# A change to a kernel

A Trainium2 kernel in Tile. Each change is traced through the code before it is run; then its result is given, and at the end why.

## The reference

~~~python
import math
import jax, jax.numpy as jnp
from jax import lax
import numpy as np
D_MODEL = 1024
BATCH = 1
SEQ = 1024
DEPTH = 2
CHUNK = 64
N_A = DEPTH // 2
N_B = DEPTH - N_A
GMLP_BLOCK = 128
GATE_DIM = 2 * D_MODEL
A_GROUPS = 8
A_GROUP_DIM = GATE_DIM // A_GROUPS
B_HEADS = 8
QK_NOPE = 128
QK_ROPE = 64
V_HEAD = 128
Q_LORA = 384
KV_LORA = 256
ROPE_THETA = 10000.0
Q_BLOCK = 128
D_FF = 4 * D_MODEL
EPS = 1e-6
kernel_name = "yoco_gmlp_mla_sqrelu_trunk"
def rmsnorm(x, g):
    xf = x.astype(jnp.float32)
    y = xf * lax.rsqrt(jnp.mean(xf * xf, axis=-1, keepdims=True) + EPS)
    return (y * g.astype(jnp.float32)).astype(x.dtype)
def layernorm(x, g, b):
    xf = x.astype(jnp.float32)
    mu = jnp.mean(xf, axis=-1, keepdims=True)
    var = jnp.mean(jnp.square(xf - mu), axis=-1, keepdims=True)
    y = (xf - mu) * lax.rsqrt(var + EPS)
    return (y * g.astype(jnp.float32) + b.astype(jnp.float32)).astype(x.dtype)
def rope_angles(positions):
    inv_freq = ROPE_THETA ** (-jnp.arange(0, QK_ROPE, 2, dtype=jnp.float32) / QK_ROPE)
    return positions.astype(jnp.float32)[..., None] * inv_freq
def apply_rope(x, ang):
    xf = x.astype(jnp.float32)
    x1, x2 = jnp.split(xf, 2, axis=-1)
    c, s = jnp.cos(ang), jnp.sin(ang)
    return jnp.concatenate([x1 * c - x2 * s, x2 * c + x1 * s], axis=-1).astype(x.dtype)
def chunk_mask(q_idx, k_idx):
    return (k_idx[None, :] // CHUNK) <= (q_idx[:, None] // CHUNK)
def gmlp_mixer(hn, w_in, ln_g, ln_b, w_s, b_s, w_out):
    B, S, _ = hn.shape
    z = jax.nn.gelu(hn @ w_in, approximate=False)
    u, v = jnp.split(z, 2, axis=-1)
    v = layernorm(v, ln_g, ln_b)
    nb = S // GMLP_BLOCK
    vb = v.reshape(B, nb, GMLP_BLOCK, A_GROUPS, A_GROUP_DIM)
    idx = jnp.arange(GMLP_BLOCK)
    ws = jnp.where(chunk_mask(idx, idx)[None], w_s, jnp.zeros_like(w_s))
    sv = jnp.einsum('gij,bnjgc->bnigc', ws, vb) + b_s.T[None, None, :, :, None]
    return (u * sv.reshape(B, S, GATE_DIM)) @ w_out
def shared_latent_kv(h, positions, src_g, w_kv_a, kv_a_g, w_kv_b):
    B, S, _ = h.shape
    hn = rmsnorm(h, src_g)
    ckv = hn @ w_kv_a
    c_kv, k_pe = ckv[..., :KV_LORA], ckv[..., KV_LORA:]
    c_kv = rmsnorm(c_kv, kv_a_g)
    kv = (c_kv @ w_kv_b).reshape(B, S, B_HEADS, QK_NOPE + V_HEAD)
    k_nope, v = kv[..., :QK_NOPE], kv[..., QK_NOPE:]
    k_pe = apply_rope(k_pe, rope_angles(positions))
    return k_nope, k_pe, v
def chunk_causal_mla_attention(q_nope, q_pe, k_nope, k_pe, v):
    B, S, H, _ = q_nope.shape
    nb = S // Q_BLOCK
    qn = q_nope.reshape(B, nb, Q_BLOCK, H, QK_NOPE).transpose(1, 0, 2, 3, 4)
    qp = q_pe.reshape(B, nb, Q_BLOCK, H, QK_ROPE).transpose(1, 0, 2, 3, 4)
    k_idx = jnp.arange(S)
    scale = (QK_NOPE + QK_ROPE) ** -0.5
    def one_block(args):
        qn_b, qp_b, i = args
        s = (jnp.einsum('bqhd,bkhd->bhqk', qn_b, k_nope).astype(jnp.float32)
             + jnp.einsum('bqhd,bkd->bhqk', qp_b, k_pe).astype(jnp.float32)) * scale
        q_idx = i * Q_BLOCK + jnp.arange(Q_BLOCK)
        s = jnp.where(chunk_mask(q_idx, k_idx)[None, None], s, jnp.finfo(jnp.float32).min)
        p = jax.nn.softmax(s, axis=-1).astype(v.dtype)
        return jnp.einsum('bhqk,bkhd->bqhd', p, v)
    out = lax.map(one_block, (qn, qp, jnp.arange(nb)))
    return out.transpose(1, 0, 2, 3, 4).reshape(B, S, H, V_HEAD)
def mla_mixer(hn, kv, positions, w_q_a, q_g, w_q_b, w_o):
    B, S, _ = hn.shape
    k_nope, k_pe, v = kv
    cq = rmsnorm(hn @ w_q_a, q_g)
    q = (cq @ w_q_b).reshape(B, S, B_HEADS, QK_NOPE + QK_ROPE)
    q_nope = q[..., :QK_NOPE]
    q_pe = apply_rope(q[..., QK_NOPE:], rope_angles(positions)[:, :, None, :])
    o = chunk_causal_mla_attention(q_nope, q_pe, k_nope, k_pe, v)
    return o.reshape(B, S, B_HEADS * V_HEAD) @ w_o
def sq_relu_mlp(hn, w1, w2):
    return jnp.square(jax.nn.relu(hn @ w1)) @ w2
def setup_inputs(seed: int = 0) -> dict:
    key = jax.random.key(seed)
    ks = jax.random.split(key, 24)
    def nrm(k, shape, fan_in, mult=1.0):
        return jax.random.normal(k, shape, jnp.float32) * (mult * fan_in ** -0.5)
    def gain(k, shape):
        return 1.0 + 0.05 * jax.random.normal(k, shape, jnp.float32)
    x = jax.random.normal(ks[0], (BATCH, SEQ, D_MODEL), jnp.float32)
    offset = jax.random.randint(ks[1], (BATCH, 1), 0, 4096, dtype=jnp.int32)
    positions = offset + jnp.arange(SEQ, dtype=jnp.int32)[None, :]
    return {
        "x": x,
        "positions": positions,
        "norm_mix_g": gain(ks[2], (DEPTH, D_MODEL)),
        "norm_mlp_g": gain(ks[3], (DEPTH, D_MODEL)),
        "a_w_in": nrm(ks[4], (N_A, D_MODEL, 2 * GATE_DIM), D_MODEL),
        "a_ln_v_g": gain(ks[5], (N_A, GATE_DIM)),
        "a_ln_v_b": 0.02 * jax.random.normal(ks[6], (N_A, GATE_DIM), jnp.float32),
        "a_w_s": nrm(ks[7], (N_A, A_GROUPS, GMLP_BLOCK, GMLP_BLOCK), GMLP_BLOCK, 0.5),
        "a_b_s": 1.0 + 0.1 * jax.random.normal(ks[8], (N_A, A_GROUPS, GMLP_BLOCK), jnp.float32),
        "a_w_out": nrm(ks[9], (N_A, GATE_DIM, D_MODEL), GATE_DIM),
        "b_w_q_a": nrm(ks[10], (N_B, D_MODEL, Q_LORA), D_MODEL),
        "b_q_norm_g": gain(ks[11], (N_B, Q_LORA)),
        "b_w_q_b": nrm(ks[12], (N_B, Q_LORA, B_HEADS * (QK_NOPE + QK_ROPE)), Q_LORA),
        "b_w_o": nrm(ks[13], (N_B, B_HEADS * V_HEAD, D_MODEL), B_HEADS * V_HEAD),
        "kv_src_norm_g": gain(ks[14], (D_MODEL,)),
        "kv_w_a": nrm(ks[15], (D_MODEL, KV_LORA + QK_ROPE), D_MODEL),
        "kv_a_norm_g": gain(ks[16], (KV_LORA,)),
        "kv_w_b": nrm(ks[17], (KV_LORA, B_HEADS * (QK_NOPE + V_HEAD)), KV_LORA),
        "mlp_w1": nrm(ks[18], (DEPTH, D_MODEL, D_FF), D_MODEL),
        "mlp_w2": nrm(ks[19], (DEPTH, D_FF, D_MODEL), D_FF, 0.5),
        "final_norm_g": gain(ks[20], (D_MODEL,)),
    }
def reference(x, positions, norm_mix_g, norm_mlp_g, a_w_in, a_ln_v_g, a_ln_v_b, a_w_s,
              a_b_s, a_w_out, b_w_q_a, b_q_norm_g, b_w_q_b, b_w_o, kv_src_norm_g, kv_w_a,
              kv_a_norm_g, kv_w_b, mlp_w1, mlp_w2, final_norm_g):
    h = x
    kv = None
    for l in range(DEPTH):
        hn = rmsnorm(h, norm_mix_g[l])
        if l < N_A:
            h = h + gmlp_mixer(hn, a_w_in[l], a_ln_v_g[l], a_ln_v_b[l], a_w_s[l],
                               a_b_s[l], a_w_out[l])
        else:
            j = l - N_A
            h = h + mla_mixer(hn, kv, positions, b_w_q_a[j], b_q_norm_g[j], b_w_q_b[j], b_w_o[j])
        h = h + sq_relu_mlp(rmsnorm(h, norm_mlp_g[l]), mlp_w1[l], mlp_w2[l])
        if l == N_A - 1:
            kv = shared_latent_kv(h, positions, kv_src_norm_g, kv_w_a, kv_a_norm_g, kv_w_b)
    return rmsnorm(h, final_norm_g)
_drawn_inputs = setup_inputs
def setup_inputs(seed=0):
    import zlib
    import numpy as np
    out = dict(_drawn_inputs(seed))
    spreads = {}
    factors = {'a_ln_v_g': 4.544,
     'a_ln_v_b': 8.0,
     'b_q_norm_g': 8.0,
     'kv_src_norm_g': 5.178,
     'kv_a_norm_g': 5.189}
    for name, (base, spread) in spreads.items():
        noise = np.random.default_rng([zlib.crc32(name.encode()), seed]).standard_normal(out[name].shape)
        drawn = base * np.exp(spread * noise) if base else spread * noise
        out[name] = __import__('jax').numpy.asarray(drawn.astype(out[name].dtype))
    for name, factor in factors.items():
        out[name] = (out[name] * factor).astype(out[name].dtype)
    return out
~~~

## The kernel

This version passes the check below. Parts that the changes do not touch are left out, as marked.

~~~python
import math
from contextlib import ExitStack
import concourse.bass as bass
import concourse.tile as tile
from concourse import mybir
from concourse.masks import make_identity
from concourse._compat import with_exitstack
F32 = mybir.dt.float32
F32R = mybir.dt.float32r
I32 = mybir.dt.int32
BF16 = mybir.dt.bfloat16
AF = mybir.ActivationFunctionType
# ... lines 13 to 15 left out
DRAM = bass.MemoryType.DRAM
P = 128
S = 1024
D = 1024
NT = S // P
# ... lines 21 to 38 left out
N_ST = 4
# ... lines 40 to 46 left out
    for _ in range(n):
# ... lines 48 to 54 left out
def trunk_kernel(ctx: ExitStack, tc: tile.TileContext, ins, out):
# ... lines 56 to 60 left out
    stp = ctx.enter_context(tc.tile_pool(name="stp", bufs=N_ST))
    t2p = ctx.enter_context(tc.tile_pool(name="t2p", bufs=N_T2))
    dpool = ctx.enter_context(tc.tile_pool(name="dpool", bufs=1, space=DRAM))
    psp = ctx.enter_context(tc.tile_pool(name="psp", bufs=8, space=PSUM))
    uid = [0]
    def nm(s):
        uid[0] += 1
        return f"{s}{uid[0]}"
    def slot(shape, dt, name):
        return act.tile(shape, dt, tag="s", name=nm(name))
    def wslot(shape, dt, name):
        return wp.tile(shape, dt, tag="w", name=nm(name))
    def t2(shape, name, dt=F32):
        return t2p.tile(shape, dt, tag="t2", name=nm(name))
    def ps(name):
        return psp.tile([P, 512], F32, tag="ps", name=nm(name))
    def flat(ap):
        return ap.rearrange("p a b -> p (a b)")
# ... lines 79 to 87 left out
    rows = [
# ... lines 89 to 92 left out
        ("qn", ins["b_q_norm_g"][0], 3), ("kvn", ins["kv_a_norm_g"], 2),
    ]
    nrow = sum(n for _, _, n in rows)
# ... lines 96 to 101 left out
    def load_gains(part):
        grow = t2([nrow, P], "grow")
        n0 = n1 = gcol[part[0][0]]
        for name, ap, n in part:
            nc.scalar.dma_start(grow[n1 - n0:n1 - n0 + n, :], ap.rearrange("(r p) -> r p", p=P))
            n1 += n
        gps = ps("gps")
        nc.tensor.transpose(gps[:, :n1 - n0], grow[:n1 - n0], ident[:n1 - n0, :n1 - n0])
# ... lines 110 to 116 stand in the diff
    load_gains(rows[:1])
    def gain(name, k):
        c = gcol[name] + k
        return gT[:, c:c + 1]
    def rsqrt(dst, src, mult, n):
        xx = cpool.tile([P, 8], F32, tag="rs_x", bufs=2, name=nm("rsx"))[:, :n]
        ii = cpool.tile([P, 8], I32, tag="rs_i", bufs=2, name=nm("rsi"))[:, :n]
        aa = cpool.tile([P, 8], F32, tag="rs_a", bufs=2, name=nm("rsa"))[:, :n]
        yy = cpool.tile([P, 8], F32, tag="rs_y", bufs=2, name=nm("rsy"))[:, :n]
        nc.vector.tensor_scalar(xx, src, mult, EPS, op0=ALU.mult, op1=ALU.add)
        nc.vector.tensor_scalar(ii, xx.bitcast(I32), 1, None, op0=ALU.logical_shift_right)
        nc.vector.tensor_scalar(yy.bitcast(I32), ii, -1.0, float(0x5F3759DF), op0=ALU.mult, op1=ALU.add)
        for it in range(3):
            nc.vector.scalar_tensor_tensor(aa, yy, -0.5, xx, op0=ALU.mult, op1=ALU.mult)
            nc.vector.tensor_tensor(aa, aa, yy, op=ALU.mult)
            nc.vector.scalar_tensor_tensor(dst if it == 2 else yy, aa, 1.5, yy, op0=ALU.add, op1=ALU.mult)
# ... lines 133 to 138 left out
    def bcast_rows(dst, col, j):
        pp = ps("bcp")
        for t in range(4):
            dg = cpool.tile([P, P], F32, tag="dg", bufs=2, name=nm("dg"))
            nc.scalar.mul(dg, ident, col[:, 4 * j + t:4 * j + t + 1])
            nc.tensor.matmul(pp[:, t * P:(t + 1) * P], lhsT=ones, rhs=dg, start=True, stop=True)
        nc.scalar.copy(dst[:, j * 512:(j + 1) * 512], pp)
    def split(hi, lo, src, eng=nc.vector):
        nc.scalar.copy(hi, src)
        eng.tensor_tensor(lo, src, hi.bitcast(F32), op=ALU.subtract)
    def split_gain(hi, lo, src, g):
        nc.scalar.mul(hi, src, g)
        nc.vector.scalar_tensor_tensor(lo, src, g, hi.bitcast(F32), op0=ALU.mult, op1=ALU.subtract)
# ... lines 152 to 165 stand in the diff
        return w
    newest = [None]
# ... lines 168 to 174 stand in the diff
    def load_rows(src, k_par, csl, pool=None):
        shape = [P, 4, csl.stop - csl.start]
        r = slot(shape, F32, "wr") if pool == "s" else wrp.tile(shape, F32, tag="wr", name=nm("wr"))
        nc.sync.dma_start(r, src[k_par][:, :, csl])
# ... lines 179 to 185 stand in the diff
            self.B, self.X = None, {}
        def __getitem__(self, n):
# ... lines 188 to 208 stand in the diff
        lo, hi = slice(0, P), slice(P, 2 * P)
        a, c = ps("a"), ps("c")
# ... lines 211 to 220 stand in the diff
        nc.scalar.copy(o11, a)
        prod(c, w_piece(S1), X[5], True)
        yield 5
# ... lines 224 to 230 stand in the diff
        nc.scalar.copy(o12, a)
        prod(c, w_piece(S2), X[3], False)
        yield 3
        nc.vector.tensor_tensor(o12, c, o12, op=ALU.add)
        finish(0, 1, o12, False)
        prod(a, w_piece(A21), X[7], False)
        yield 7
        nc.vector.tensor_tensor(o22, a, o22, op=ALU.add)
        finish(1, 1, o22, False)
        b = ps("b")
        prod(b, w_piece(A12), X[2], True)
        yield 2
        nc.vector.tensor_tensor(o11, b, o11, op=ALU.add)
        finish(0, 0, o11, False)
        prod(a, w_piece(A22), X[4], False)
        yield 4
        finish(1, 0, a, True)
    def run(g):
        for _ in g:
            pass
# ... lines 251 to 259 stand in the diff
    def rope_tables():
        import numpy as np
        pos = t2([NT, 2, P], "pos")
        pos_i = pos[:, 0].bitcast(I32)
        nc.sync.dma_start(pos_i, ins["positions"].rearrange("o (t p) -> (o t) p", p=P))
        nc.vector.tensor_copy(pos[:, 1], pos_i)
        pps = ps("pps")
        nc.tensor.transpose(pps[:, :NT], pos[:, 1], ident[:NT, :NT])
        posT = cpool.tile([P, NT], F32, name="posT")
        nc.vector.tensor_copy(posT, pps[:, :NT])
        invf = (THETA ** (-np.arange(0, DR, 2) / float(DR))).astype(np.float32)
        fr = slot([P, 4, NT * NF], F32, "rope_f")
        i2 = slot([P, 4, NT * NF], F32R, "rope_i")
        it, rr = i2[:, 0:2].bitcast(I32), i2[:, 2]
        ang, lo, acc, f = (fr[:, i] for i in range(4))
# ... lines 275 to 282 left out
        hi = rr.bitcast(F32)
        nc.vector.tensor_tensor(lo, ang, hi, op=ALU.subtract)
# ... lines 285 to 301 left out
        nc.vector.tensor_scalar(f, acc, 0.25, None, op0=ALU.add)
        wrap(f)
        yield
        nc.scalar.activation(flat(sinT), acc, AF.Sin, scale=2.0 * math.pi)
        nc.scalar.activation(flat(cosT), f, AF.Sin, scale=2.0 * math.pi)
    def rope(dst, src, t0, nt, nh, eng=nc.vector):
# ... lines 308 to 310 left out
        for (p1, p2, op, d) in ((x1, x2, ALU.subtract, dst[:, :, :, 0:NF]), (x2, x1, ALU.add, dst[:, :, :, NF:DR])):
            tt = t2([P, 2, nt, nh, NF], "rt")
# ... lines 313 to 318 left out
    raw0 = {}
    def x_half(j, xt):
        for i in range(2):
            raw0[i, j] = [slot([P, 2, 512], F32, "xr") for _ in range(2)]
            for pp in range(2):
                for p2 in range(2):
                    k = 2 * (2 * pp + p2) + i
                    pt = ps("xtp")
                    for t in range(4):
                        nc.tensor.transpose(pt[:, t * P:(t + 1) * P], xt[t][:, k * P:(k + 1) * P], ident)
                    if p2 == 0:
                        nc.scalar.copy(raw0[i, j][pp][:, p2], pt)
                    else:
                        nc.vector.tensor_copy(raw0[i, j][pp][:, p2], pt)
    def x_keep(j):
        for i in range(2):
            for pp in range(2):
                nc.sync.dma_start(h_d[0][i, j, pp], raw0[i, j][pp])
    def x_norm(j, xt):
        for t in range(4):
            junk = t2([P, D], "junk", BF16)
            nc.scalar.activation(junk, xt[t], AF.Square, accum_out=ssx[:, 4 * j + t:4 * j + t + 1])
        rsqrt(rx[:, 4 * j:4 * j + 4], ssx[:, 4 * j:4 * j + 4], 1.0 / D, 4)
    w_in = by_parity(ins["a_w_in"][0])
    def in_rows(a, csl):
        r = load_rows(w_in, a, csl)
        g = gT[:, gcol["mix0"] + a:gcol["mix0"] + 8:2].unsqueeze(2).broadcast_to([P, 4, 256])
        nc.gpsimd.tensor_tensor(r, r, g, op=ALU.mult)
        return r
    def v_rows(g2, m, a):
        c0 = GATE + g2 * 512 + m * 256
# ... lines 350 to 368 stand in the diff
        R = R_v if g2 == 0 else {(m, a): v_rows(g2, m, a) for a, m in ((0, 0), (1, 0), (0, 1), (1, 1))}
        def tok_prod(o, src, xq, first):
            w = [wslot([P, 4, 256], F32R, "wv") for _ in range(2)]
            split(w[0], w[1], src)
            for t in range(4):
# ... lines 374 to 380 stand in the diff
            return ap.rearrange("p (a b) -> p a b", b=256)
        def v_out(V, m, j, psum=None):
            for t in range(4):
                src = V[:, t, :] if psum is None else psum[t // 2][:, (t % 2) * 256:(t % 2 + 1) * 256]
                nc.scalar.activation(V[:, t, :], src, AF.Gelu, scale=rx[:, 4 * j + t:4 * j + t + 1])
                nc.vector.bn_stats(stats[:, 4 * j + t, 2 * g2 + m, :], V[:, t, :])
            nc.sync.dma_start(v_d[2 * g2 + m, j], V)
        a = [ps("va") for _ in range(2)]
        tok_prod(a, R[0, 0], X0[1], True)
        V11 = slot([P, 4, 256], F32, "V")
        for q in range(2):
            nc.scalar.copy(V11[:, 2 * q:2 * q + 2], bank(a[q]))
        b = [ps("vb") for _ in range(2)]
# ... lines 394 to 424 stand in the diff
        bcast_rows(rbc, rx, j)
    mv = cpool.tile([P, NT, 2], F32, name="mv")
    for t in range(NT):
        nc.vector.bn_aggr(mv[:, t, :], stats[:, t].rearrange("p g s -> p (g s)"))
    rstd = cpool.tile([P, NT], F32, name="rstd")
    rsqrt(rstd, mv[:, :, 1], 1.0, NT)
    def spatial(g):
        wsb = cpool.tile([P, 2, P], F32, tag="wsb", bufs=2, name=nm("wsb"))
        nc.sync.dma_start(wsb[:, 0], ins["a_w_s"][0, g])
        nc.sync.dma_start(wsb[:, 1], ins["a_b_s"][0, g:g + 1].broadcast_to([P, BLK]))
        nc.vector.memset(wsb[0:CHUNK, 0, CHUNK:BLK], 0.0)
        wps = ps("wsp")
        nc.tensor.transpose(wps[:, 0:P], wsb[:, 0], ident)
        wsT = cpool.tile([P, 2, P], F32R, tag="wsT", bufs=2, name=nm("wsT"))
        split(wsT[:, 0], wsT[:, 1], wps[:, 0:P])
        for part in range(2):
            nc.tensor.matmul(wps[:, P:2 * P], lhsT=onesr, rhs=wsT[:, part], start=part == 0, stop=part == 1)
        B2 = cpool.tile([P, 2, P], F32, tag="B2", bufs=2, name=nm("B2"))
        for m in range(2):
            nc.vector.scalar_tensor_tensor(B2[:, m, :], wps[:, P:2 * P], gain("lnb", 2 * g + m), wsb[:, 1],
                                           op0=ALU.mult, op1=ALU.add)
        return wsT, B2
    spat = [spatial(0)]
    for g in range(GROUPS):
        R = [in_rows(a, slice(g * 256, (g + 1) * 256)) for a in range(2)]
        wsT, B2 = spat.pop(0)
        if g + 1 < GROUPS:
            spat.append(spatial(g + 1))
        V = []
        for j in range(2):
            v = slot([P, 4, 256], F32, "V")
            nc.sync.dma_start(v, v_d[g, j])
            for t in range(4):
# ... lines 458 to 464 stand in the diff
                nc.vector.tensor_tensor(u, src, rbc[:, sl], op=ALU.mult)
            else:
                nc.vector.tensor_tensor(u, u, rbc[:, sl], op=ALU.mult)
            nc.scalar.activation(u, u, AF.Gelu)
            vh = wslot([P, 2, 4, P], F32R, "vh")
            split(vh[:, 0], vh[:, 1], V[j][:, :, m * P:(m + 1) * P], nc.gpsimd)
            sv = t2([P, 4, P], "sv")
            for q in range(2):
                pv = ps("svp")
                for t in range(2):
                    for vi in range(2):
                        nc.tensor.matmul(pv[:, t * 256:(t + 1) * 256], lhsT=vh[:, vi, 2 * q + t, :], rhs=flat(wsT),
                                         start=vi == 0, stop=vi == 1)
                pv = pv.rearrange("p (t w b) -> p t w b", t=2, w=2)
                sq = sv[:, 2 * q:2 * q + 2]
                nc.vector.scalar_tensor_tensor(sq, pv[:, :, 1], gain("lng", 2 * g + m),
                                               B2[:, m, :].unsqueeze(1).broadcast_to([P, 2, P]),
# ... lines 482 to 534 stand in the diff
                        nc.scalar.dma_start(hnext[i, j, m // 2][:, m % 2], hn)
# ... lines 536 to 604 stand in the diff
        if (i, p) == (0, 0):
            nc.scalar.activation(ssq[:, sl], hn, AF.Square)
        else:
            sq = t2([P, 512], "sq")
            nc.scalar.activation(sq, hn, AF.Square)
            nc.gpsimd.tensor_tensor(ssq[:, sl], ssq[:, sl], sq, op=ALU.add)
    def collector(gname):
        ssq = cpool.tile([P, S], F32, tag="ssq", name=nm("ssq"))
        order = {}
        def after(i, j, p, hn, x):
            if gname is None:
                nc.scalar.copy(x, hn)
            else:
                nc.scalar.mul(x, hn, gain(gname, 2 * p + i))
            first = order.setdefault(j, (i, p))
            squares(ssq, *((0, j, 0) if first == (i, p) else (1, j, 1)), hn)
        return ssq, after
    class Factors:
        def __init__(self, ssq):
            self.ssq = ssq
            self.r = cpool.tile([P, NT], F32, tag="r", bufs=1, name=nm("r"))
            self.rb = cpool.tile([P, S], F32, tag="rbc", name=nm("rbc"))
        def sums(self, q):
            rsqrt(self.r[:, 4 * q:4 * q + 4], tok_sums(self.ssq, q, "tsum"), 1.0 / D, 4)
        def bcast(self, q):
            bcast_rows(self.rb, self.r, q)
# ... lines 631 to 643 stand in the diff
                j = b ^ 1
                rj = rb[:, j * 512:(j + 1) * 512]
# ... lines 646 to 652 stand in the diff
            n = [next(g) for g in pair][0]
            with tc.issue_after(newest[0]):
                if n in (1, 6):
                    fac.sums(n // 6)
                if n in (3, 2):
                    fac.bcast(3 - n)
        for g in pair:
# ... lines 660 to 666 stand in the diff
        def __init__(self, wsrc, gname, cols, nlat, gn, tag, place):
            self.cols, self.nlat, self.gn, self.tag = cols, nlat, gn, tag
            self.wt = []
            for k in range(NK):
                r = t2([P, cols], tag + "wr")
                nc.sync.dma_start(r, wsrc[k * P:(k + 1) * P, :])
                w = {"wr": lambda: wrp.tile([P, 2, cols], F32R, tag="wr", name=nm("wl")),
                     "w": lambda: wslot([P, 2, cols], F32R, "wl"),
                     "s": lambda: slot([P, 2, cols], F32R, "wl")}[place[k]]()
                split_gain(w[:, 0], w[:, 1], r, gain(gname, k))
                self.wt.append(w)
            self.ss = cpool.tile([P, NT], F32, name=tag + "ss")
            self.rl = cpool.tile([P, NT], F32, name=tag + "rl")
            self.raw = {}
            self.T = [[None, None] for _ in range(nlat // P)]
        def rows(self, j, then=None):
            cols, nlat = self.cols, self.nlat
            for tt in range(4):
                t = 4 * j + tt
                if tt % 2 == 0:
                    self.raw[t // 2] = slot([P, 2, cols], F32, self.tag + "raw")
# ... lines 688 to 694 stand in the diff
                    then()
                rr = self.raw[t // 2][:, t % 2, :]
                nc.scalar.mul(rr, o, rh[:, t:t + 1])
                junk = t2([P, QL], "junk")
                nc.scalar.activation(junk[:, :nlat], rr[:, :nlat], AF.Square, accum_out=self.ss[:, t:t + 1])
        def normalise(self, j):
            nlat = self.nlat
            rsqrt(self.rl[:, 4 * j:4 * j + 4], self.ss[:, 4 * j:4 * j + 4], 1.0 / nlat, 4)
            for t in range(4 * j, 4 * j + 4):
                rr = self.raw[t // 2][:, t % 2, :nlat]
                nc.vector.tensor_scalar(rr, rr, self.rl[:, t:t + 1], None, op0=ALU.mult)
        def turn(self, j):
            for k in range(self.nlat // P):
                pt = ps("ltp")
                for t in range(4):
                    tb = 4 * j + t
                    nc.tensor.transpose(pt[:, t * P:(t + 1) * P], self.raw[tb // 2][:, tb % 2, k * P:(k + 1) * P], ident)
# ... lines 712 to 726 left out
        for part in range(2):
# ... lines 728 to 734 left out
    class RopeQueries:
        def __init__(self, hh, eng):
            self.eng = eng
            wa, wb = wslot([P, 2, 2, 4 * DR], F32R, "wqp"), wslot([P, 2, 2, 4 * DR], F32R, "wqp")
            self.w = [wa[:, 0], wa[:, 1], wb[:, 0]]
            for k in range(3):
                r = t2([P, 4, DR], "wqr")
                nc.sync.dma_start(r, wqb[:, k, 4 * hh:4 * hh + 4, DN:DN + DR])
                split(self.w[k][:, 0], self.w[k][:, 1], flat(r))
            self.out = [slot([P, S], F32R, "qpe") for _ in range(4)]
# ... lines 745 to 771 left out
        w = stp.tile([shape[0], 2] + shape[1:], F32R, tag="st", name=nm(name))
# ... lines 773 to 812 left out
            w = [stp.tile([P, 3, DN], F32R, tag="st", name=nm("wq")) for _ in range(2)]
# ... lines 814 to 848 left out
    def turn(jp, prob):
        PT = []
        for g in range(jp + 1):
# ... lines 852 to 859 left out
            PT.append(x)
        return PT
    def mix(h, jp, PT):
        vt = vts[h // 2]
        nkb = 2 * jp + 2
        vsl = slice((h % 2) * DV, (h % 2 + 1) * DV)
        po = ps("po")
        for kb in range(nkb):
            q0 = P if kb == nkb - 1 else 0
            c0 = 256 * (kb % 2)
            for ip, (vi, pi) in enumerate(PASSES):
                nc.tensor.matmul(po[:, q0:256], lhsT=vt[kb // 2][:, vi, kb % 2, vsl],
                                 rhs=PT[kb // 2][:, pi, c0:c0 + 256 - q0],
                                 start=(kb == 0 and ip == 0), stop=(kb == nkb - 1 and ip == 2))
        if (h, jp // 2) not in ofs:
            ofs[h, jp // 2] = [t2([P, 512], "of"), 0]
        of = ofs[h, jp // 2]
# ... lines 877 to 883 stand in the diff
    def first_half():
        for i in range(2):
            X2[i, 0] = quarter(raw2[i, 0])
        L["kv"] = Latent(ins["kv_w_a"], "src", KVL + DR, KVL, "kvn", "kv", ["s"] * 8)
    mlp(0, raw1, fac1, h_d[1], h_d[2], after2, raw2, rope_tables(), first_half)
# ... lines 889 to 891 left out
    lq = Latent(ins["b_w_q_a"][0], "mix1", QL, QL, "qn", "q", ["w"] * 4 + ["wr"] * 4)
    kv.rows(0, lambda: factors(0))
    for i in range(2):
        X2[i, 1] = quarter(raw2[i, 1])
    lq.rows(0)
    kx = rope_key(kv.raw, 0)
# ... lines 898 to 905 left out
    wv, wk, wk1 = values_w(0), keys_w(0), keys_w(1)
# ... lines 907 to 912 left out
    kts[0] = project(wk, ckvT, "kt")
# ... lines 914 to 921 left out
    steps = [(h, jp) for h in range(H) for jp in range(NT // 2)]
    prob = {st: [] for st in steps}
    scores(*steps[0], prob[steps[0]], 0)
    scores(*steps[0], prob[steps[0]], 1)
    rq.rotate(1)
    raw3 = {}
# ... lines 928 to 934 stand in the diff
        if n == 28:
            next(w_o)
        if nxt is None:
            next(w_o)
        if at == 3:
            PT = turn(jp, prob.pop((h, jp)))
        if nxt:
            scores(*nxt, prob[nxt], 0)
        if at < 3:
            PT = turn(jp, prob.pop((h, jp)))
        if nxt:
            scores(*nxt, prob[nxt], 1)
        mix(h, jp, PT)
# ... lines 948 to 990 left out
    def after4(i, j, p, hn, x, half=None):
# ... lines 992 to 1036 left out
~~~

## The check

Each version is built for the chip and then run in the instruction-level simulator with its race detector on. The run must end, and the outputs must be finite and agree with the reference within bounds. A version can fail by a data race, a semaphore race, a deadlock, NaN or inf, wrong values, a read of memory that it has not written, or a refusal by the build. The simulator fills memory that was never written with NaN and refuses most reads of bytes that still belong to an earlier tile. Tile gives a tile its slot at its first write; tiles of one tag take their slots in the order in which the code first writes them, while other ready work may be reordered; a deadlock over slots is found when the kernel is built.

## Change 1, to the kernel above

~~~diff
--- before.py
+++ after.py
@@ -110,7 +110,7 @@
         nc.vector.tensor_copy(gT[:, n0:n1], gps[:, :n1 - n0])
     xin = ins["x"].rearrange("o (t p) d -> (o t) p d", p=P)
     xt = []
-    for t in range(4):
+    for t in range(4, NT):
         xx = slot([P, D], F32, "x")
         nc.sync.dma_start(xx, xin[t])
         xt.append(xx)
@@ -152,14 +152,14 @@
     PASSES = ((0, 0), (0, 1), (1, 0))
     def quarter(raw):
         q = []
-        for p in range(4):
-            x = slot([P, 2, 512], F32R, "xq")
-            split(x[:, 0], x[:, 1], raw[p // 2][:, p % 2])
-            q.append(x)
+        for r in raw:
+            x = [slot([P, 2, 512], F32R, "xq") for _ in range(2)]
+            split(flat(x[0]), flat(x[1]), flat(r))
+            q += [[part[:, p] for part in x] for p in range(2)]
         return q
-    def tsum(dst, a, b, op, engines=None):
-        for x, y, z, e in zip(dst, a, b, engines or (nc.vector, nc.vector)):
-            e.tensor_tensor(flat(x), flat(y), flat(z), op=op)
+    def tsum(dst, a, b):
+        for x, y, z in zip(dst, a, b):
+            nc.vector.tensor_tensor(flat(x), flat(y), flat(z), op=ALU.subtract)
     def w_piece(src):
         w = wslot([P, 2, 4, P], F32R, "w")
         split(w[:, 0], w[:, 1], src)
@@ -168,7 +168,7 @@
     def prod(o, w, xq, first):
         for p in range(4):
             for ip, (wi, xi) in enumerate(PASSES):
-                mm = nc.tensor.matmul(o, lhsT=w[:, wi, p, :], rhs=xq[p][:, xi, :],
+                mm = nc.tensor.matmul(o, lhsT=w[:, wi, p, :], rhs=xq[p][xi],
                                       start=first and p == 0 and ip == 0, stop=p == 3 and ip == 2,
                                       skip_group_check=True)
         newest[0] = mm.ins
@@ -179,7 +179,6 @@
         return r
     def by_parity(w):
         return w.rearrange("(p i q) c -> i q p c", i=2, q=P)
-    TENG = (nc.vector, nc.gpsimd)
     class Resident:
         def __init__(self, raw, flip):
             self.raw, self.flip = raw, flip
@@ -188,21 +187,21 @@
             f, raw = self.flip, self.raw
             if n not in self.X:
                 if n in (1, 2, 3):
-                    self.X[n] = quarter(raw[{1: (f, f), 2: (1 - f, f), 3: (1 - f, 1 - f)}[n]])
+                    self.X[n] = quarter(raw[{1: (0, f), 2: (1, f), 3: (1, 1 - f)}[n]])
                     return self.X[n]
                 if self.B is None:
-                    self.B = {(a, b): raw[(a ^ f, b ^ f)] for a in range(2) for b in range(2)}
+                    self.B = {(a, b): raw[(a, b ^ f)] for a in range(2) for b in range(2)}
                 B = self.B
                 if n == 5:
                     T1 = [slot([P, 2, 512], F32, "T1") for _ in range(2)]
-                    tsum(T1, B[0, 1], B[0, 0], ALU.subtract, TENG)
+                    tsum(T1, B[0, 1], B[0, 0])
                     B[0, 0] = T1
                 elif n == 6:
-                    tsum(B[0, 0], B[1, 1], B[0, 0], ALU.subtract, TENG)
+                    tsum(B[0, 0], B[1, 1], B[0, 0])
                 elif n == 7:
-                    tsum(B[0, 1], B[1, 1], B[0, 1], ALU.subtract, TENG)
+                    tsum(B[0, 1], B[1, 1], B[0, 1])
                 elif n == 4:
-                    tsum(B[0, 0], B[1, 0], B[0, 0], ALU.subtract, TENG)
+                    tsum(B[0, 0], B[1, 0], B[0, 0])
                 self.X[n] = quarter(B[0, 1] if n == 7 else B[0, 0])
             return self.X[n]
     def pair_block(X, R, finish):
@@ -211,10 +210,10 @@
         A11, A21, A12, A22 = R[0][:, :, lo], R[0][:, :, hi], R[1][:, :, lo], R[1][:, :, hi]
         w1 = w_piece(A11)
         S1 = stp.tile([P, 4, P], F32, tag="st", name=nm("S1"))
-        nc.gpsimd.tensor_tensor(S1, A21, A22, op=ALU.add)
+        nc.vector.tensor_tensor(S1, A21, A22, op=ALU.add)
         S2 = stp.tile([P, 4, P], F32, tag="st", name=nm("S2"))
-        nc.gpsimd.tensor_tensor(S2, S1, A11, op=ALU.subtract)
-        nc.gpsimd.tensor_tensor(A21, A11, A21, op=ALU.subtract)
+        nc.vector.tensor_tensor(S2, S1, A11, op=ALU.subtract)
+        nc.vector.tensor_tensor(A21, A11, A21, op=ALU.subtract)
         prod(a, w1, X[1], True)
         yield 1
         o11 = t2([P, 512], "o11")
@@ -224,7 +223,7 @@
         o22 = t2([P, 512], "o22")
         nc.scalar.copy(o22, c)
         w6 = w_piece(S2)
-        nc.gpsimd.tensor_tensor(S2, A12, S2, op=ALU.subtract)
+        nc.vector.tensor_tensor(S2, A12, S2, op=ALU.subtract)
         prod(a, w6, X[6], False)
         yield 6
         o12 = t2([P, 512], "o12")
@@ -251,9 +250,37 @@
     def scratch(n, name):
         return dpool.tile([n, 2, 2, 2, P, 2, 512], F32, name=name)
     h_d = [scratch(1, f"h_d{i}")[0] for i in range(4)]
-    y_d = [scratch(4, f"y_d{i}") for i in range(2)]
-    g_d = scratch(2, "g_d")
-    o_d = scratch(1, "o_d")
+    class Seven:
+        def __init__(self, nch, flip, name):
+            self.d = dpool.tile([nch, 7, 2, P, 2, 512], F32, name=name)
+            self.flip = flip
+            self.got = {}
+        def store(self, n, f, t):
+            nc.sync.dma_start(self.d[f // 4, n - 1, f % 4 // 2][:, f % 2], t)
+        def put(self, f, i, j, t):
+            b = j ^ self.flip
+            B = self.got.setdefault(f, {})
+            B[i, b] = t
+            if (i, b) != (0, 1):
+                self.store({(0, 0): 1, (1, 0): 2, (1, 1): 3}[i, b], f, t)
+            def minus(n, x, y, inplace=False):
+                t = x if inplace else t2([P, 512], f"T{n}")
+                nc.vector.tensor_tensor(t, x, y, op=ALU.subtract)
+                self.store(n, f, t)
+                B[n] = t
+            if 7 not in B and (0, 1) in B and (1, 1) in B:
+                minus(7, B[1, 1], B[0, 1])
+            if 5 not in B and 7 in B and (0, 0) in B:
+                minus(5, B[0, 1], B[0, 0], True)
+            if 6 not in B and 5 in B:
+                minus(6, B[1, 1], B[5], True)
+            if 4 not in B and 6 in B and (1, 0) in B:
+                minus(4, B[1, 0], B[6])
+            if 4 in B:
+                del self.got[f]
+    y_q = [Seven(4, 1, f"y_d{i}") for i in range(2)]
+    g_q = Seven(2, 1, "g_d")
+    o_q = Seven(1, 1, "o_d")
     NF = DR // 2
     cosT = cpool.tile([P, NT, NF], F32, name="cosT")
     sinT = cpool.tile([P, NT, NF], F32, name="sinT")
@@ -350,19 +377,19 @@
         return in_rows(a, slice(c0, c0 + 256))
     R_v = {(m, a): v_rows(0, m, a) for a, m in ((0, 0),)}
     xt2 = []
-    for t in range(4, NT):
+    for t in range(4):
         xx = slot([P, D], F32, "x")
         nc.sync.dma_start(xx, xin[t])
         xt2.append(xx)
     R_v.update({(m, a): v_rows(0, m, a) for a, m in ((1, 0), (0, 1), (1, 1))})
-    x_half(0, xt)
-    X0 = Resident(raw0, 0)
+    x_half(1, xt)
+    X0 = Resident(raw0, 1)
     X0[1], X0[2]
+    x_keep(1)
+    x_half(0, xt2)
     x_keep(0)
-    x_half(1, xt2)
-    x_keep(1)
-    x_norm(0, xt)
-    x_norm(1, xt2)
+    x_norm(1, xt)
+    x_norm(0, xt2)
     v_d = dpool.tile([GROUPS, 2, P, 4, 256], F32, name="v_d")
     stats = cpool.tile([P, NT, GROUPS, 6], F32, name="stats")
     for g2 in range(GROUPS // 2):
@@ -374,7 +401,7 @@
                 oo = o[t // 2][:, (t % 2) * 256:(t % 2 + 1) * 256]
                 for p in range(4):
                     for ip, (wi, xi) in enumerate(((0, 0), (1, 0), (0, 1))):
-                        nc.tensor.matmul(oo, lhsT=xq[p][:, xi, t * P:(t + 1) * P], rhs=w[wi][:, p, :],
+                        nc.tensor.matmul(oo, lhsT=xq[p][xi][:, t * P:(t + 1) * P], rhs=w[wi][:, p, :],
                                          start=first and t % 2 == 0 and p == 0 and ip == 0,
                                          stop=p == 3 and ip == 2, skip_group_check=True)
         def bank(ap):
@@ -394,31 +421,31 @@
         tok_prod(b, R[0, 1], X0[2], True)
         for q in range(2):
             nc.vector.tensor_tensor(V11[:, 2 * q:2 * q + 2], bank(b[q]), V11[:, 2 * q:2 * q + 2], op=ALU.add)
-        v_out(V11, 0, 0)
+        v_out(V11, 0, 1)
         S1 = wslot([P, 4, 256], F32, "vS1")
-        nc.gpsimd.tensor_tensor(S1, R[1, 0], R[1, 1], op=ALU.add)
+        nc.vector.tensor_tensor(S1, R[1, 0], R[1, 1], op=ALU.add)
         c = [ps("vc") for _ in range(2)]
         tok_prod(c, S1, X0[5], True)
         V22 = slot([P, 4, 256], F32, "V")
         for q in range(2):
             nc.scalar.copy(V22[:, 2 * q:2 * q + 2], bank(c[q]))
-        nc.gpsimd.tensor_tensor(S1, S1, R[0, 0], op=ALU.subtract)
+        nc.vector.tensor_tensor(S1, S1, R[0, 0], op=ALU.subtract)
         tok_prod(a, S1, X0[6], False)
         V12 = slot([P, 4, 256], F32, "V")
         for q in range(2):
             nc.scalar.copy(V12[:, 2 * q:2 * q + 2], bank(a[q]))
-        nc.gpsimd.tensor_tensor(R[0, 0], R[0, 0], R[1, 0], op=ALU.subtract)
+        nc.vector.tensor_tensor(R[0, 0], R[0, 0], R[1, 0], op=ALU.subtract)
         tok_prod(a, R[0, 0], X0[7], False)
         for q in range(2):
             nc.vector.tensor_tensor(V22[:, 2 * q:2 * q + 2], bank(a[q]), V22[:, 2 * q:2 * q + 2], op=ALU.add)
-        v_out(V22, 1, 1)
+        v_out(V22, 1, 0)
         tok_prod(a, R[1, 1], X0[4], False)
-        v_out(slot([P, 4, 256], F32, "V"), 1, 0, a)
-        nc.gpsimd.tensor_tensor(S1, R[0, 1], S1, op=ALU.subtract)
+        v_out(slot([P, 4, 256], F32, "V"), 1, 1, a)
+        nc.vector.tensor_tensor(S1, R[0, 1], S1, op=ALU.subtract)
         tok_prod(c, S1, X0[3], False)
         for q in range(2):
             nc.vector.tensor_tensor(V12[:, 2 * q:2 * q + 2], bank(c[q]), V12[:, 2 * q:2 * q + 2], op=ALU.add)
-        v_out(V12, 0, 1)
+        v_out(V12, 0, 0)
         if g2 == 0:
             load_gains(rows[1:])
     for j in range(2):
@@ -458,7 +485,8 @@
                 nc.vector.tensor_scalar(v[:, t, :], v[:, t, :], mv[:, 4 * j + t, 0:1], rstd[:, 4 * j + t:4 * j + t + 1],
                                         op0=ALU.subtract, op1=ALU.mult)
             V.append(v)
-        def gate(m, j, u, in_psum):
+        def gate(m, b, u, in_psum):
+            j = b ^ 1
             sl = slice(j * 512, (j + 1) * 512)
             if in_psum:
                 src, u = u, t2([P, 512], "u")
@@ -482,53 +510,56 @@
                                                op0=ALU.mult, op1=ALU.add)
                 nc.vector.scalar_tensor_tensor(sq, pv[:, :, 0], gain("lng", 2 * g + m), sq, op0=ALU.mult, op1=ALU.add)
             nc.vector.tensor_tensor(u, u, flat(sv), op=ALU.mult)
-            nc.sync.dma_start(g_d[g // 4, m, j, g % 4 // 2][:, g % 2], u)
+            g_q.put(g, m, j, u)
         run(pair_block(X0, R, gate))
-    def down(acc, y, nch, wsrc, hprev, hnext, after, order=(1, 2, 5, 6, 7, 4, 3), last=None, rpool=(None, "s"),
+    GIVES = {1: ((0, 0),), 2: ((0, 0),), 5: ((1, 1), (0, 1)), 6: ((0, 1),), 7: ((1, 1),), 4: ((1, 0),), 3: ((0, 1),)}
+    def down(acc, y, wsrc, hprev, hnext, after, order=(1, 2, 5, 3, 6, 7, 4), rpool=("s", None), last=None,
              halves=False):
         waiting = []
-        def load_acc(i, j):
+        nch, flip = y.d.shape[0], y.flip
+        chained = order.index(3) == order.index(5) + 1
+        gives = dict(GIVES)
+        if chained:
+            gives[5] = ((1, 1),)
+        ends = {c: max((order.index(n), n) for n in gives if c in gives[n])[1] for c in ((0, 0), (0, 1), (1, 0), (1, 1))}
+        def load_acc(i, b):
+            j = b ^ flip
             acc[i, j] = [slot([P, 2, 512], F32, "acc") for _ in range(2)]
             for pp in range(2):
                 nc.sync.dma_start(acc[i, j][pp], hprev[i, j, pp])
         def flush():
             while waiting:
                 after(*waiting.pop(0))
+        lo, hi = slice(0, P), slice(P, 2 * P)
         for ch in range(nch):
             wk = by_parity(wsrc[ch * 1024:(ch + 1) * 1024])
-            B, R = {}, []
-            def loadB(i, j):
-                B[i, j] = []
+            R = {}
+            def loadQ(n):
+                q = []
                 for pp in range(2):
                     r = slot([P, 2, 512], F32, "yr")
-                    nc.sync.dma_start(r, y[ch, i, j, pp])
-                    B[i, j].append(r)
-            def loadR(m):
-                R.append([load_rows(wk, a, slice(m * 256, (m + 1) * 256), rpool[m // 2]) for a in range(2)])
-            loadB(0, 0)
-            loadR(0)
-            if ch == 0:
-                load_acc(0, 0)
-            loadR(1)
-            loadB(*((1, 0) if order[1] == 2 else (0, 1)))
-            loadR(2)
-            loadR(3)
+                    nc.sync.dma_start(r, y.d[ch, n - 1, pp])
+                    q.append(r)
+                return q
+            def loadR(m, a):
+                R[m, a] = load_rows(wk, a, slice(m * 256, (m + 1) * 256), rpool[a])
+            Q = {order[0]: loadQ(order[0])}
+            for m in range(4):
+                loadR(m, 0)
+                if ch == 0 and m == 1:
+                    load_acc(0, 0)
+            Q[order[1]] = loadQ(order[1])
+            for m in range(4):
+                loadR(m, 1)
             if ch == 0:
                 yield
-            def load_rest():
-                if ch == 0:
-                    load_acc(1, 1)
-                    load_acc(0, 1)
-                loadB(*((0, 1) if order[1] == 2 else (1, 0)))
-                loadB(1, 1)
-                if ch == 0:
-                    load_acc(1, 0)
-            lo, hi = slice(0, P), slice(P, 2 * P)
             a = [ps("da") for _ in range(4)]
-            def put(i, j, m, src, last):
+            S, c = {}, {}
+            def put(i, b, m, src, final):
+                j = b ^ flip
                 x = acc[i, j][m // 2][:, m % 2]
                 flush()
-                if last and ch == nch - 1:
+                if final and ch == nch - 1:
                     hn = t2([P, 512], "hn")
                     nc.vector.tensor_tensor(hn, src, x, op=ALU.add)
                     if hnext is not None:
@@ -536,69 +567,56 @@
                     waiting.append((i, j, m, hn, x))
                 else:
                     nc.vector.tensor_tensor(x, src, x, op=ALU.add)
-            for n in order:
+            def piece(n, m):
+                A11, A21, A12, A22 = R[m, 0][:, :, lo], R[m, 0][:, :, hi], R[m, 1][:, :, lo], R[m, 1][:, :, hi]
                 if n == 5:
-                    tsum(B[0, 0], B[0, 1], B[0, 0], ALU.subtract, TENG)
-                elif n == 6:
-                    tsum(B[0, 0], B[1, 1], B[0, 0], ALU.subtract, TENG)
-                elif n == 7:
-                    tsum(B[0, 1], B[1, 1], B[0, 1], ALU.subtract, TENG)
-                elif n == 4:
-                    tsum(B[1, 0], B[1, 0], B[0, 0], ALU.subtract, TENG)
-                xq = quarter(B[{2: (1, 0), 7: (0, 1), 4: (1, 0), 3: (1, 1)}.get(n, (0, 0))])
-                if halves and ch == nch - 1 and n == 3:
-                    ws, os = [], []
-                    for m in range(4):
-                        A12 = R[m][1][:, :, lo]
-                        nc.gpsimd.tensor_tensor(A12, A12, R[m][0][:, :, lo], op=ALU.subtract)
-                        ws.append(w_piece(A12))
-                        os.append(ps("dc"))
+                    S[m] = stp.tile([P, 4, P], F32, tag="st", name=nm("S"))
+                    nc.vector.tensor_tensor(S[m], A21, A22, op=ALU.add)
+                    w = w_piece(S[m])
+                    nc.vector.tensor_tensor(S[m], S[m], A11, op=ALU.subtract)
+                    return w
+                if n == 7:
+                    nc.vector.tensor_tensor(A21, A11, A21, op=ALU.subtract)
+                elif n == 3:
+                    nc.vector.tensor_tensor(A12, A12, S[m], op=ALU.subtract)
+                return w_piece({1: A11, 2: A12, 3: A12, 4: A22, 6: S[m] if m in S else None, 7: A21}[n])
+            for at, n in enumerate(order):
+                xq = quarter(Q.pop(n))
+                if at + 2 < len(order):
+                    Q[order[at + 2]] = loadQ(order[at + 2])
+                if halves and ch == nch - 1 and at == len(order) - 1:
+                    ws = [piece(n, m) for m in range(4)]
                     for half in range(2):
                         sl = slice(half * 256, (half + 1) * 256)
                         for m in range(4):
                             for p in range(4):
                                 for ip, (wi, xi) in enumerate(PASSES):
-                                    nc.tensor.matmul(os[m][:, sl], lhsT=ws[m][:, wi, p, :], rhs=xq[p][:, xi, sl],
-                                                     start=half == 0 and p == 0 and ip == 0, stop=p == 3 and ip == 2,
-                                                     skip_group_check=True)
+                                    nc.tensor.matmul(a[m][:, sl], lhsT=ws[m][:, wi, p, :], rhs=xq[p][xi][:, sl],
+                                                     start=False, stop=p == 3 and ip == 2, skip_group_check=True)
                             flush()
-                            x = acc[0, 1][m // 2][:, m % 2, sl]
+                            x = acc[1, flip][m // 2][:, m % 2, sl]
                             hn = t2([P, 256], "hn")
-                            nc.vector.tensor_tensor(hn, os[m][:, sl], x, op=ALU.add)
-                            waiting.append((0, 1, m, hn, x, half))
+                            nc.vector.tensor_tensor(hn, a[m][:, sl], x, op=ALU.add)
+                            waiting.append((1, flip, m, hn, x, half))
                     break
                 for m in range(4):
-                    A11, A21, A12, A22 = R[m][0][:, :, lo], R[m][0][:, :, hi], R[m][1][:, :, lo], R[m][1][:, :, hi]
-                    if n == 5:
-                        S1 = stp.tile([P, 4, P], F32, tag="st", name=nm("S1"))
-                        nc.gpsimd.tensor_tensor(S1, A21, A22, op=ALU.add)
-                        nc.gpsimd.tensor_tensor(A21, A11, A21, op=ALU.subtract)
-                        nc.gpsimd.tensor_tensor(A11, S1, A11, op=ALU.subtract)
-                    elif n == 3:
-                        nc.gpsimd.tensor_tensor(A12, A12, A11, op=ALU.subtract)
-                    w = w_piece({1: A11, 2: A12, 6: A11, 7: A21, 4: A22, 3: A12}.get(n) if n != 5 else S1)
-                    o = a[m] if n in (1, 6, 7, 4) else ps("dc")
-                    prod(o, w, xq, n not in (6, 7, 4))
-                    if n == 1:
-                        put(0, 0, m, o, False)
-                    elif n == 2:
-                        put(0, 0, m, o, True)
-                    elif n == 5:
-                        put(1, 1, m, o, False)
-                        put(0, 1, m, o, False)
-                    elif n == 6:
-                        put(0, 1, m, o, False)
-                    elif n == 7:
-                        put(1, 1, m, o, True)
-                    elif n == 4:
-                        put(1, 0, m, o, True)
+                    w = piece(n, m)
+                    if n in (1, 6, 7, 4):
+                        o = a[m]
+                    elif n == 3 and chained:
+                        o = c[m]
                     else:
-                        put(0, 1, m, o, True)
-                    if last is not None and ch == nch - 1 and n == order[-1] and m == 1:
+                        o = c[m] = ps("dc")
+                    prod(o, w, xq, n in (1, 2, 5) or (n == 3 and not chained))
+                    for i, b in gives[n]:
+                        put(i, b, m, o, ends[i, b] == n)
+                    if last is not None and ch == nch - 1 and at == len(order) - 1 and m == 1:
                         last()
                 yield
-                if n == 1:
-                    load_rest()
+                if ch == 0 and at == 0:
+                    load_acc(1, 1)
+                    load_acc(0, 1)
+                    load_acc(1, 0)
         flush()
     def squares(ssq, i, j, p, hn):
         sl = slice(j * 512, (j + 1) * 512)
@@ -631,13 +649,13 @@
     ssq1, after1 = collector("mlp0")
     fac1 = Factors(ssq1)
     raw1 = {}
-    run(down(raw1, g_d, 2, ins["a_w_out"][0], h_d[0], h_d[1], after1))
+    run(down(raw1, g_q, ins["a_w_out"][0], h_d[0], h_d[1], after1))
     def mlp(l, raw, fac, hprev, hnext, after, acc, between=iter(()), last=None, halves=False):
         w1 = by_parity(ins["mlp_w1"][l])
         X = Resident(raw, 1)
         rb = fac.rb
         def block(f):
-            R = [load_rows(w1, a ^ 1, slice(f * 256, (f + 1) * 256)) for a in range(2)]
+            R = [load_rows(w1, a, slice(f * 256, (f + 1) * 256)) for a in range(2)]
             def relu2(m, b, z, in_psum):
                 if f > 1:
                     next(between, None)
@@ -646,7 +664,7 @@
                 y = t2([P, 512], "y") if in_psum else z
                 nc.vector.scalar_tensor_tensor(y, z, 0.0, rj, op0=ALU.max, op1=ALU.mult)
                 nc.scalar.activation(y, y, AF.Square)
-                nc.sync.dma_start(y_d[l][f // 4, m, j, f % 4 // 2][:, f % 2], y)
+                y_q[l].put(f, m, j, y)
             return pair_block(X, R, relu2)
         pair = block(0), block(1)
         for _ in range(7):
@@ -660,7 +678,7 @@
             run(g)
         for f in range(2, DFF // 256):
             run(block(f))
-        run(down(acc, y_d[l], 4, ins["mlp_w2"][l], hprev, hnext, after, last=last, halves=halves))
+        run(down(acc, y_q[l], ins["mlp_w2"][l], hprev, hnext, after, last=last, halves=halves))
     rh = cpool.tile([P, NT], F32, name="rh")
     X2, raw2 = {}, {}
     class Latent:
@@ -688,7 +706,7 @@
                 o = ps("lps")[:, :cols]
                 for k in range(NK):
                     for ip, (wi, xi) in enumerate(((0, 0), (1, 0), (0, 1))):
-                        nc.tensor.matmul(o, lhsT=X2[k % 2, j][k // 2][:, xi, tt * P:(tt + 1) * P],
+                        nc.tensor.matmul(o, lhsT=X2[k % 2, j][k // 2][xi][:, tt * P:(tt + 1) * P],
                                          rhs=self.wt[k][:, wi, :],
                                          start=k == 0 and ip == 0, stop=k == NK - 1 and ip == 2)
                 if tt == 0 and then is not None:
@@ -877,7 +895,7 @@
         nc.scalar.copy(of[0][:, (jp % 2) * 256:(jp % 2 + 1) * 256], po[:, :256])
         of[1] += 1
         if of[1] == 2:
-            nc.scalar.dma_start(o_d[0, h % 2, jp // 2, h // 4][:, h // 2 % 2], of[0])
+            o_q.put(h // 2, h % 2, jp // 2, of[0])
     kts, qts, vts, qpe = {}, {}, {}, []
     ssq2, after2 = collector(None)
     L = {}
@@ -928,7 +946,7 @@
     w = {}
     ssq3, after3 = collector("mlp1")
     fac3 = Factors(ssq3)
-    w_o = down(raw3, o_d, 1, ins["b_w_o"][0], h_d[2], h_d[3], after3, (1, 5, 2, 6, 7, 4, 3), rpool=("s", "s"))
+    w_o = down(raw3, o_q, ins["b_w_o"][0], h_d[2], h_d[3], after3, (1, 5, 3, 6, 7, 2, 4), ("s", "s"))
     for n, (h, jp) in enumerate(steps):
         at = n % 4
         nxt = steps[n + 1] if n + 1 < len(steps) else None
~~~

### Trace

1. The hunks, in order.
   - `xt` loads tiles 4..7 first (tag "s").
   - `quarter` gives, per raw tile, one hi tile and one lo tile. `tsum` becomes subtract on the vector engine.
   - `prod` indexes `xq[p][xi]`. `TENG` goes. `Resident` flips only the token half.
   - `pair_block` sums move from gpsimd to vector.
   - `Seven` replaces `y_d`, `g_d`, `o_d`: seven DRAM operands per chunk, made in `put` from t2 tiles.
   - The x section and v section swap token halves; `gate` uses `j = b ^ 1`.
   - `down` is rewritten: `loadQ(n)`, `R[m, a]`, `S` in stp, banks `a` and `c`, chaining of 3 onto 5.
   - `mlp` uses `load_rows(w1, a, ...)` and `y_q`. `Latent` uses `[xi]`.
   - `mix` calls `o_q.put`. `w_o` takes order `(1, 5, 3, 6, 7, 2, 4)`.

2. `quarter`. Does the slot count or layout change? Before: four [P,2,512] tiles per call. Now two raws times two tiles, also four. `q += [[part[:, p] for part in x] for p in range(2)]` gives four entries, each [hi, lo] of [P,512]. `xq[p][xi]`, `xq[p][xi][:, sl]` and `X2[k % 2, j][k // 2][xi][:, ...]` all fit. The split is 1024 wide in SBUF, written by scalar then by vector. Closed.

3. `Resident` with f = 1. n=1 is raw[0,1], n=2 raw[1,1], n=3 raw[1,0]; B(a,b) is raw[a, b^1]. `X0[1], X0[2]` need raw0[0,1] and raw0[1,1], both made by `x_half(1, xt)` just before. `x_keep(0)` and `x_keep(1)` are issued before product 7 overwrites B[0,1] = raw0[0,0]. In v, products 1 and 2 make V11 for half 1, matching `v_out(V11, 0, 1)`; V22 and V12 go to half 0, product 4 to half 1. Weight rows in `mlp` drop `a ^ 1` together with the row flip. Closed.

4. Engine moves: every S1/S2 operand is an SBUF fp32 tile, legal on the vector engine. Closed.

5. `Seven.put` for gate. Finish order is (0,1), (1,1), (0,0), (1,0).
   - (0,1) is held.
   - (1,1): store 3, then T7 = B11-B01, store 7.
   - (0,0): store 1, then B01 becomes B01-B00, store 5; B11 becomes B11-T1, store 6.
   - (1,0): store 2, then T4 = B10-T2, store 4.

   These are the seven right operands. In-place writes follow the stores' reads, and Tile orders them. The index for f = 7 of g is chunk 1, `f % 4 // 2` = 1, `f % 2` = 1. In range. Could t2 run out? In the paired mlp blocks six o tiles plus T7 make seven live; `N_T2` is in the left-out lines 40 to 46, so no verdict rests on it.

6. `down` with (1,2,5,3,6,7,4). chained is true, so gives[5] is (1,1).
   - a = P1, then P1+P6, then +P7, then +P4.
   - c from 5 is read into (1,1), then 3 accumulates on it with start false, giving P5+P3 into (0,1).
   - Sums: (0,0) = P1+P2; (0,1) = P5+P3+P1+P6; (1,1) = P5 + P1+P6+P7; (1,0) = P1+P6+P7+P4. Correct.

   Banks: 4 `da` + 4 `dc` = 8, equal to `bufs=8`. stp holds S[0..3], equal to `N_ST = 4`, read last in product 6. A12 is read by 2 before 3 overwrites it. Closed for g and the mlps. The `halves` branch accumulates product 4 on a[m] and uses acc[1, 1], which is (1,0) flipped. Closed.

7. `w_o`: who writes what the prefetch reads? The first `next(w_o)` comes at `if n == 28:`, at the top of step (7, 0). It runs to the first `yield`, past `Q = {order[0]: loadQ(order[0])}` and `Q[order[1]] = loadQ(order[1])`. With this order they read operands 1 and 5 over all of f = 0..3.
   - Operand 1 is (i,b) = (0,0), so even heads with j = 1. For f = 3 that is head 6, stored when `of[1] == 2` after jp = 3, step 27. Written before step 28. Closed.
   - Operand 5 needs `5 not in B and 7 in B and (0, 0) in B`, and 7 needs `(1, 1) in B`. For f = 3, (1,1) is head 7, j = 0, complete after jp = 0 and 1. `mix(h, jp, PT)` for jp = 1 is step 29, at the end of its body.

   Check with earlier f: f = 0 gets 5 at head 1, jp 1, step 5; f = 1 at step 13; f = 2 at step 21; f = 3 at step 29. So at step 28 the piece `o_q.d[0, 4, 1][:, 1]` has not been written, and the load `nc.sync.dma_start(r, y.d[ch, n - 1, pp])` with pp = 1 reads all of [P,2,512], that piece included.

8. Can Tile turn the order round? Dependencies follow the traced order: the load of operand 5 is traced before the store of its f = 3 part, so the store is made to wait on the load (write after read), never the reverse. The old prefetch read (0,0) and (0,1), even heads only, all done by step 27; the new one reads an operand that also waits on head 7 through the condition on 7. The DRAM tile is `o_d`, used only by `o_q`, and no other printed line fills it. The bytes are read before any write, so in the simulator they are NaN. Product 5 of `w_o` would carry them into c[m], then into (1,1) and (0,1).

9. Does that wait close a cycle? Slots asked for before the first yield: new 2 + 4 + 2 + 2 + 4 = 14 in "s"; old 2 + 8 + 2 + 2 = 14. The load waits on no f = 3 store. No new cycle shows.

10. A second place in `w_o`: product 2 follows product 3. For 3, `piece` runs `nc.vector.tensor_tensor(A12, A12, S[m], op=ALU.subtract)` in place on R[m, 1]. Then for 2 it returns `w_piece` of A12, which now holds A12 - S2. P2 would be (A12-S2)·B21, so (0,0) would be wrong. This is certain too, but comes later than the load and would show only as values.

11. `loadQ(order[at + 2])` for at = 0 asks for operand 3 in the second `next(w_o)`, at step 31 where `nxt is None`. Operand 3 of f = 3 is stored at step 29. Closed. Operand 6 is stored at step 29 as well; 7 too; 2 and 4 at the end of step 31, and their loads come at later products. The lines that run the rest of `w_o` are left out, but the `mix` of step 31 follows the only `next` of that step. Closed.

12. Ranking. Both faults in `w_o` are certain on every schedule. The first met is the prefetch of operand 5 at step 28, a read of DRAM scratch whose f = 3 part is written only at step 29; the overwritten A12 comes after. The forecast is a read of memory never written, which would otherwise appear as NaN in product 5.

Verdict before the run: it reads memory that it has not written, or goes out of bounds (chance of passing: 3 in 100).

### Result

The version produced NaN or inf.

~~~text
NonfiniteError: o_d_109 has 65536 nan elements, 50%
~~~

## Trying a fix

Step 7 found it: the 65536 NaN elements of `o_d_109` are the unwritten [P, 512] piece for f = 3 of operand 5, 50% of one [P, 2, 512] load at step 28. That load must follow the first `yield`. Step 10's A12 slip is mended by placing 2 before 3.

~~~diff
--- before.py
+++ after.py
@@ -549,9 +549,9 @@
                 if ch == 0 and m == 1:
                     load_acc(0, 0)
-            Q[order[1]] = loadQ(order[1])
             for m in range(4):
                 loadR(m, 1)
             if ch == 0:
                 yield
+            Q[order[1]] = loadQ(order[1])
             a = [ps("da") for _ in range(4)]
             S, c = {}, {}
@@ -947,5 +947,5 @@
     ssq3, after3 = collector("mlp1")
     fac3 = Factors(ssq3)
-    w_o = down(raw3, o_q, ins["b_w_o"][0], h_d[2], h_d[3], after3, (1, 5, 3, 6, 7, 2, 4), ("s", "s"))
+    w_o = down(raw3, o_q, ins["b_w_o"][0], h_d[2], h_d[3], after3, (1, 5, 6, 7, 2, 3, 4), ("s", "s"))
     for n, (h, jp) in enumerate(steps):
         at = n % 4
~~~

The second `next(w_o)`, at step 31, now loads 5 and 6, both stored at step 29; operands 2 and 4 are loaded later. Product 3 takes its own bank and `gives[5]` keeps both quarters, so the sums hold. `S` stays live until product 3, still four tiles of "st". The changed order of slot requests in "s" and a fault that the NaN hid are the remaining risks. Chance of passing: 84 in 100.

The patched version passed the check.

The run confirms that the two edits together pass; no run tested either alone, nor was the patched version run on a chip. The patch cures the early read and, by the code, the A12 overwrite. It gives up the prefetch of operand 5 before the first `yield`, and in `w_o` the chaining of product 3 onto 5. The load did not have to move: operand 5 needs only (0,0) and (0,1), which for f = 3 are complete at step 27, so `put` was another place to mend. Dropping the condition `7 in B` would not be enough there. Operand 5 is made in place on `B[0, 1]`, which operand 7 still has to read, so it would need a tile of its own, and the condition for operand 6 would have to ask for (1,1).

## Why change 1 failed

The rule comes from the check: memory never written is NaN. Tile orders by the traced code, so a load traced before the store of its bytes gets no data from it. Before the change, the early loads took blocks that needed no odd head, and the order `(1, 5, 2, 6, 7, 4, 3)` read A12 for product 2 before product 3 overwrote it. The fault would be met on a chip too (not run): by the code's order the load takes whatever the scratch held, so product 5 gets wrong data.

The trace in hindsight. Steps 7 and 8 decided it, and both hold. Step 12 and the verdict named the kind of failure as a read of unwritten memory; the run reported the same fault as NaN. Recounted and agreeing: 14 "s" slots on both sides in step 9, heads 1, 3, 5 and 7 at steps 5, 13, 21 and 29 for operand 5, and eight PSUM tiles. Step 5 left t2 capacity open, since `N_T2` is left out. The failing version reached the simulator, so its build found no deadlock over slots; the passing run shows the same for the patched version. Step 10's second fault is real by the code, but the failing run did not reach a comparison of values. The patched version lacks it, since its order reads `A12` for product 2 before product 3 writes it.

To carry over. When a consumer's prefetch is switched from raw blocks to derived operands, find, for every piece that the load reads, the step at which that operand's store condition becomes true, and compare the latest of these with the step that issues the load. When the product order is changed too, check which in-place overwrites precede a later reader of the same piece.
